# A change to a kernel

A Trainium2 kernel in Tile for eight cores. Each change is traced through the code before it is run; then its result is given, and at the end why.

## The inputs

From the reference program:

~~~python
D_MODEL = 1024
BATCH = 1
SEQ = 512
DEPTH = 1
D_MIX = D_MODEL
MOBA_HEADS = 8
MOBA_HEAD_DIM = 64
D_MOBA = MOBA_HEADS * MOBA_HEAD_DIM
GMLP_GROUPS = 8
GMLP_GROUP_DIM = 64
D_GMLP = GMLP_GROUPS * GMLP_GROUP_DIM
D_IN_PROJ = 3 * D_MOBA + 2 * D_GMLP
MOBA_BLOCK = 256
MOBA_TOPK = 3
Q_CHUNK = 128
GMLP_CHUNK = 128
NUM_BUCKETS = 32
REL_MAX_DISTANCE = 128
D_FF = -(-(8 * D_MODEL) // (3 * 256)) * 256
EPS = 1e-6
NEG = -1e9
kernel_name = 'hybrid_moba_chunked_gmlp_block'
_drawn_inputs = setup_float32
def setup_float32(seed: int = 0) -> dict:
    key = jax.random.key(0)
    ks = jax.random.split(key, 16)
    def nrm(k, shape, scale):
        return jax.random.normal(k, shape, jnp.float32) * scale
    return {
        'x': nrm(ks[0], (BATCH, SEQ, D_MODEL), 1.0),
        'rel_bias': nrm(ks[1], (NUM_BUCKETS, MOBA_HEADS), 0.3),
        'norm_mix': 1.0 + nrm(ks[2], (DEPTH, D_MODEL), 0.05),
        'w_in': nrm(ks[3], (DEPTH, D_MODEL, D_IN_PROJ), D_MODEL ** -0.5),
        'gmlp_ln_g': 1.0 + nrm(ks[4], (DEPTH, D_GMLP), 0.05),
        'gmlp_ln_b': nrm(ks[5], (DEPTH, D_GMLP), 0.02),
        'w_spatial': nrm(ks[6], (DEPTH, GMLP_GROUPS, GMLP_CHUNK, GMLP_CHUNK), GMLP_CHUNK ** -0.5),
        'b_spatial': 1.0 + nrm(ks[7], (DEPTH, GMLP_GROUPS, GMLP_CHUNK), 0.1),
        'out_norm_b': 1.0 + nrm(ks[8], (DEPTH, D_MOBA), 0.05),
        'out_norm_a': 1.0 + nrm(ks[9], (DEPTH, D_GMLP), 0.05),
        'w_out': nrm(ks[10], (DEPTH, D_MIX, D_MODEL), D_MIX ** -0.5),
        'norm_ffn': 1.0 + nrm(ks[11], (DEPTH, D_MODEL), 0.05),
        'w_gate': nrm(ks[12], (DEPTH, D_MODEL, D_FF), D_MODEL ** -0.5),
        'w_up': nrm(ks[13], (DEPTH, D_MODEL, D_FF), D_MODEL ** -0.5),
        'w_down': nrm(ks[14], (DEPTH, D_FF, D_MODEL), D_FF ** -0.5),
        'norm_final': 1.0 + nrm(ks[15], (D_MODEL,), 0.05),
    }
def setup_float32(seed=0):
    import zlib
    import numpy as np
    out = dict(_drawn_inputs(seed))
    spreads = {}
    factors = {'gmlp_ln_g': 3.917, 'gmlp_ln_b': 21.745}
    for name, (base, spread) in spreads.items():
        noise = np.random.default_rng([zlib.crc32(name.encode()), seed]).standard_normal(out[name].shape)
        drawn = base * np.exp(spread * noise) if base else spread * noise
        out[name] = __import__('jax').numpy.asarray(drawn.astype(out[name].dtype))
    for name, factor in factors.items():
        out[name] = (out[name] * factor).astype(out[name].dtype)
    return out
def setup_inputs():
    return {k: jnp.asarray(v).astype(jnp.bfloat16) for k, v in setup_float32(0).items()}
~~~

## The kernel

This version passes the check below.

~~~python
import math
from contextlib import ExitStack
import ml_dtypes
import numpy as np
import concourse.bass as bass
from concourse import mybir
from concourse.kernels.custom_comms.mesh import (
    tile_mesh_allgather_device,
    tile_mesh_alltoall_device,
)
ALU = mybir.AluOpType
ACT = mybir.ActivationFunctionType
AX = mybir.AxisListType
BF = mybir.dt.bfloat16
F32 = mybir.dt.float32
GROUPS = [list(range(8))]
ALL = ("core_a", "core_b", "hbm")
EPS = 1e-6
NEG = -1e9
def input_shard_spec():
    return {
        "rel_bias": (None, ALL),
        "gmlp_ln_g": (None, ALL),
        "gmlp_ln_b": (None, ALL),
        "w_spatial": (None, ALL, None, None),
        "b_spatial": (None, ALL, None),
        "w_gate": (None, None, ALL),
        "w_up": (None, None, ALL),
        "w_down": (None, ALL, None),
    }
def bucket_onehot():
    w = np.arange(640)
    dist = 511 - w
    n = np.maximum(dist, 0)
    nf = np.maximum(n, 16).astype(np.float32)
    large = 16 + (
        np.log(nf / np.float32(16)) / np.float32(math.log(128 / 16)) * np.float32(16)
    ).astype(np.int32)
    bucket = np.where(n < 16, n, np.minimum(large, 31))
    oh = np.zeros((33, 640), np.float32)
    oh[bucket, w] = 1.0
    oh[:, dist < 0] = 0.0
    oh[32, dist < 0] = NEG
    return oh.astype(ml_dtypes.bfloat16)
def const_bf16():
    c = np.zeros((128, 386), np.float32)
    p = np.arange(128)
    c[p, p] = 1.0
    c[p, 128 + 127 - p] = 1.0
    c[:, 256:384] = p[None, :] >= p[:, None]
    c[:64, 384] = 1.0 / 512
    c[64:, 385] = 1.0 / 512
    return c.astype(ml_dtypes.bfloat16)
def const_f32():
    p = np.arange(128)
    c = np.zeros((128, 160), np.float32)
    c[:, :128] = (p[:, None] % 32 == p[None, :] % 32) / 1024.0
    c[:, 128:] = (p[:, None] % 32 == np.arange(32)[None, :]) / 4.0
    return c
MT = [(0, 128), (128, 128), (256, 96)]
EXPSET = "exp_and_others"
def kernel(tc, ins, outs):
    nc = tc.nc
    out = outs[0]
    x = ins["x"][0]
    onehot_d = nc.inline_tensor(bucket_onehot(), name="bucket_onehot")
    cbf_d = nc.inline_tensor(const_bf16(), name="const_bf")
    cf_d = nc.inline_tensor(const_f32(), name="const_f")
    E = mybir.EngineType
    with ExitStack() as es:
        sb = es.enter_context(tc.sbuf_pool(name="sb", bufs=1))
        pp = es.enter_context(tc.psum_pool(name="pp", bufs=7))
        ps1 = es.enter_context(tc.psum_pool(name="ps1", bufs=1))
        es.enter_context(
            tc.manual_schedule(engines={E.PE, E.Activation, E.DVE, E.SP})
        )
        misc = ps1.tile([128, 512], F32, name="misc")
        def T(shape, dt, name):
            return sb.tile(shape, dt, name=name)
        def bank(name):
            return pp.tile([128, 512], F32, name=name, tag="bank")
        def small(name):
            return misc[:, 0:256]
        def mm(o, l, r, start=True, stop=True, **kw):
            nc.tensor.matmul(o, l, r, start=start, stop=stop, **kw)
        q2 = nc.scalar
        gq = nc.gpsimd
        xt = [T([128, 1024], BF, f"xt{i}") for i in range(4)]
        w_sb = T([128, 8, 320], BF, "w_sb")
        wv = ins["w_in"][0].rearrange("(k p) (c h j) -> p k c h j", p=128, c=5, h=8)
        def load_x(i):
            return (q2 if i < 2 else nc.sync).dma_start(out=xt[i][:], in_=x[128 * i : 128 * i + 128, :])
        load_x(0)
        cbf = T([128, 386], BF, "cbf")
        q2.dma_start(out=cbf[:, 0:128], in_=cbf_d[:, 0:128])
        load_x(1)
        nc.scalar.preload_act_table(ACT.Gelu_apprx_tanh)
        ident, anti, triu = cbf[:, 0:128], cbf[:, 128:256], cbf[:, 256:384]
        sel = cbf[:, 384:386]
        grows = T([8, 128], BF, "grows")
        gq.dma_start(out=grows[:], in_=ins["norm_mix"][0].rearrange("(k p) -> k p", p=128))
        tblc = T([33, 1], BF, "tblc")
        oh = T([33, 640], BF, "oh")
        gq.dma_start(out=tblc[0:32, :], in_=ins["rel_bias"][:, :])
        pid = nc.sync.partition_id()
        nc.sync.dma_start(out=oh[:], in_=onehot_d[:, :])
        def load_w(slot, c):
            nc.sync.dma_start(
                out=w_sb[:, :, 64 * slot : 64 * slot + 64],
                in_=wv[:, :, c, bass.ds(pid, 1), :].rearrange("p k o j -> p k (o j)"),
            )
        xr = [T([128, 256], BF, f"xr{h}") for h in range(2)]
        late = []
        def load_after(d, ins, reason):
            tc.add_manual_dep(
                d.ins, ins.name,
                mybir.DependencyInfo(mybir.DependencyClass.Sync, mybir.DependencyReason.DATA),
                reason=reason,
            )
        def load_late(o, i, ins_before=None):
            d = nc.sync.dma_start(out=o, in_=i)
            late.append(d.ins)
            depth = 4 if len(late) < 8 else 3
            if ins_before is not None:
                load_after(d, ins_before, "the exchange goes first")
            elif len(late) > depth:
                load_after(d, late[-1 - depth], "bound the loads in flight")
        rb = T([128, 5], BF, "rb")
        toep = T([128, 512], BF, "toep")
        dr = es.enter_context(tc.tile_pool(name="dr", bufs=1, space=bass.MemoryType.DRAM))
        rb_d = dr.tile([1, 640], BF, name="rb_d")
        def store_bias():
            nc.sync.dma_start(out=rb_d[:].rearrange("o (b p) -> p (o b)", p=128), in_=rb[:])
        def load_toep():
            src = rb_d[:]
            nc.sync.dma_start(out=toep[:], in_=bass.AP(src.tensor, src.offset, [[1, 128], [1, 512]]))
        growf = T([8, 128], BF, "growf")
        gfT = T([128, 8], F32, "gfT")
        gfin = T([128, 256], BF, "gfin")
        wo = T([128, 8, 1024], BF, "wo")
        wov = ins["w_out"][0].rearrange("(h r d) n -> h d r n", h=2, r=8)
        wg = T([128, 8, 352], BF, "wg")
        wu = T([128, 8, 352], BF, "wu")
        wd = T([128, 3, 1024], BF, "wd")
        def load_xr_piece(h, j):
            nc.sync.dma_start(
                out=xr[h][32 * j : 32 * j + 32, :],
                in_=x[bass.ds(pid * 32 + 256 * h, 32), 256 * j : 256 * j + 256],
            )
        def load_gain_piece(t, src, j):
            nc.sync.dma_start(
                out=t[32 * j : 32 * j + 32, :],
                in_=src[256 * j : 256 * j + 256].unsqueeze(0).broadcast_to([32, 256]),
            )
        def load_wo(n0, n1, ins_before=None):
            for n in range(n0, n1):
                r0, p = 2 * (n // 2), slice(64 * (n % 2), 64 * (n % 2) + 64)
                load_late(wo[p, r0 : r0 + 2, :], wov[n % 2, :, r0 : r0 + 2, :], ins_before)
                if n == 0:
                    load_small(1)
                elif 2 <= n < 4:
                    load_xr_piece(0, n - 2)
                elif n == 7:
                    load_xr_piece(0, 2)
                    load_xr_piece(0, 3)
        def load_ffn():
            load_small(len(small_loads))
            for k0 in range(0, 8, 4):
                for t, nm in ((wg, "w_gate"), (wu, "w_up")):
                    load_late(
                        t[:, k0 : k0 + 4, :],
                        ins[nm][0].rearrange("(k p) n -> p k n", p=128)[:, k0 : k0 + 4, :],
                    )
        identf = T([128, 128], F32, "identf")
        def load_last(ins_before):
            for m, (o, sz) in enumerate(MT):
                d = nc.sync.dma_start(out=wd[0:sz, m, :], in_=ins["w_down"][0, o : o + sz, :])
                if m == 0:
                    load_after(d, ins_before, "the exchange goes first")
                load_xr_piece(1, m)
            load_xr_piece(1, 3)
            for j in range(4):
                load_gain_piece(gfin, ins["norm_final"], j)
        wsp = T([128, 128], BF, "wsp")
        lnb = T([2, 64], BF, "lnb")
        rsb = T([2, 2, 128], BF, "rsb")
        nc.vector.memset(lnb[:], 1.0)
        lng = T([128, 64], BF, "lng")
        growo = T([8, 128], BF, "growo")
        cf = T([128, 160], F32, "cf")
        pair, selt = cf[:, 0:128], cf[:, 128:160]
        small_loads = [
            (cbf[:, 128:386], cbf_d[:, 128:386]),
            (wsp[:], ins["w_spatial"][0, 0]),
            (lng[:], ins["gmlp_ln_g"][0:1, :].broadcast_to([128, 64])),
            (cf[:], cf_d[:, :]),
        ]
        def load_rows():
            for o, i in (
                (growf[:], ins["norm_ffn"][0].rearrange("(k p) -> k p", p=128)),
                (growo[:, 0:64], ins["out_norm_b"][0].rearrange("(k p) -> k p", p=64)),
                (growo[:, 64:128], ins["out_norm_a"][0].rearrange("(k p) -> k p", p=64)),
            ):
                load_after(gq.dma_start(out=o, in_=i), pool_ins[-1], "the normalization goes first")
        def load_small(n):
            for _ in range(n):
                o, i = small_loads.pop(0)
                nc.sync.dma_start(out=o, in_=i)
        for o, i in (
            (lnb[0:1, :], ins["gmlp_ln_b"][0:1, :]),
            (rsb[1:2], ins["b_spatial"][0].unsqueeze(1).broadcast_to([1, 2, 128])),
        ):
            first = gq.dma_start(out=o, in_=i)
        for stream in ("s0", "s1", "y0", "y1", "h000", "h002", "h010", "h100", "h102", "h110", "z00", "z01", "z10", "z110", "z111", "o00", "o02", "o10", "o11", "o12", "o13"):
            tc.hold_ready_signals(GROUPS, first.ins, stream=stream)
        zero = T([128, 256], BF, "zero")
        nc.vector.memset(zero[:], 0.0)
        nhalf = T([128, 2], F32, "nhalf")
        nc.vector.memset(nhalf[:], -0.5)
        epst = T([128, 1], F32, "epst")
        nc.vector.memset(epst[:], EPS)
        onec = T([128, 1], BF, "onec")
        nc.vector.memset(onec[:], 1.0)
        ones = T([128, 128], BF, "ones")
        nc.vector.memset(ones[:], 1.0)
        nc.vector.memset(tblc[32:33, :], 1.0)
        v_sb = T([128, 4, 64], BF, "v_sb")
        def warm(n):
            ps = bank("warm")
            for _ in range(n):
                mm(ps[0:1, 0:256], zero[:, 0:1], zero[:])
        pool_ins = []
        def rsqrt_pool(name, src, n):
            t = T([128, n], F32, f"{name}_t")
            nc.vector.tensor_scalar(t[:], src, EPS, None, ALU.add)
            r = T([128, n], F32, f"{name}_r")
            pool_ins.append(nc.gpsimd.tensor_tensor(r[:], t[:], nhalf[:, 0:n], ALU.pow).ins)
            return r
        kT = T([64, 512], BF, "kT")
        gT = T([128, 8], F32, "gT")
        goT = T([128, 8], F32, "goT")
        st = [
            {"ms": T([128, 4], F32, f"ms{h}")} for h in range(2)
        ]
        def rel_bias_mm():
            bps = st[0]["bps"] = bank("bias")
            for b in range(5):
                mm(bps[:, b : b + 1], oh[:, 128 * b : 128 * b + 128], tblc[:])
        def mix_gain_mm():
            mm(misc[:, 8:16], grows[:], ident[0:8, 0:8])
        def bias_gain_out():
            nc.vector.tensor_copy(rb[:], misc[:, 0:5])
            nc.vector.tensor_copy(gT[:], misc[:, 8:16])
        def sq_act(i, part=None):
            w = 1024 if part is None else 512
            o = 0 if part is None else 512 * part
            junk = T([128, w], BF, f"junka{i}{part or 0}")
            st[i // 2]["sq_ins"] = nc.scalar.activation(
                junk[:], xt[i][:, o : o + w], ACT.Square, scale=1.0 / 32,
                accum_out=st[i // 2]["ms"][:, 2 * (part or 0) + i % 2 : 2 * (part or 0) + i % 2 + 1],
            ).ins
        def sq_dve(i, part):
            junk = T([128, 512], BF, f"junkb{i}{part}")
            o = 512 * part
            nc.vector.scalar_tensor_tensor(
                junk[:], xt[i][:, o : o + 512], 1.0 / 1024, xt[i][:, o : o + 512], ALU.mult, ALU.mult,
                accum_out=st[i // 2]["ms"][:, 2 * part + i % 2 : 2 * part + i % 2 + 1],
            )
        def x_rstd(h):
            s = st[h]
            s["rs"] = T([128, 2], F32, f"rs{h}")
            me = s["me"] = T([128, 2], F32, f"me{h}")
            if h == 0:
                nc.vector.tensor_scalar(me[:], s["ms"][:, 0:2], EPS, None, ALU.add)
            else:
                nc.vector.scalar_tensor_tensor(me[:], s["ms"][:, 0:2], EPS, s["ms"][:, 2:4], ALU.add, ALU.add)
            nc.gpsimd.tensor_tensor(s["rs"][:], me[:], nhalf[:], ALU.pow)
        def x_diag(h, cs=(0, 1)):
            s = st[h]
            if 0 in cs:
                s["dg"] = T([128, 2, 128], BF, f"dg{h}")
            for c in cs:
                nc.vector.tensor_scalar(
                    s["dg"][:, c, :], ident, s["rs"][:, c : c + 1], None, ALU.mult
                )
        def x_bcast(h):
            s = st[h]
            s["ps_rbc"] = bank(f"ps_rbc{h}")
            for c in range(2):
                mm(s["ps_rbc"][:, 128 * c : 128 * c + 128], ones[:], s["dg"][:, c, :])
        def x_bcast_out(h):
            s = st[h]
            s["rbc"] = T([128, 256], BF, f"rbc{h}")
            nc.scalar.copy(s["rbc"][:], s["ps_rbc"][:, 0:256])
        def transposes(h, c, khs=(0, 1)):
            if c == 0:
                st[h]["hT"] = T([128, 8, 256], BF, f"hT{h}")
            for kh in khs:
                ps = st[h][f"ps_t{c}{kh}"] = bank(f"ps_t{h}{c}{kh}")
                for k in range(4):
                    kk = 4 * kh + k
                    mm(ps[:, 128 * k : 128 * k + 128], xt[2 * h + c][:, 128 * kk : 128 * kk + 128], ident)
        def transposes_out(h, c, kh, on_act):
            hT = st[h]["hT"]
            psv = st[h][f"ps_t{c}{kh}"][:].rearrange("p (k t) -> p k t", k=4)
            if on_act:
                for k in range(4):
                    kk = 4 * kh + k
                    nc.scalar.activation(
                        hT[:, kk, 128 * c : 128 * c + 128], psv[:, k, :], ACT.Copy, scale=gT[:, kk : kk + 1]
                    )
            else:
                st[h]["hT_ins"] = nc.vector.tensor_tensor(
                    hT[:, 4 * kh : 4 * kh + 4, 128 * c : 128 * c + 128], psv,
                    gT[:, 4 * kh : 4 * kh + 4].unsqueeze(2).broadcast_to([128, 4, 128]), ALU.mult,
                ).ins
        def proj_tok(h, name, o, fill=None):
            hT = st[h]["hT"]
            ps = bank(f"ps_{name}{h}")
            for c in range(2):
                for k in range(8):
                    if k % 4 == 0 and fill:
                        fill(2 * c + k // 4)
                    mm(ps[:, 64 * c : 64 * c + 64], hT[:, k, 128 * c : 128 * c + 128], w_sb[:, k, o : o + 64],
                       k == 0, k == 7)
            st[h]["ps_" + name] = ps
        def proj_u(h, k0=0, k1=8):
            hT = st[h]["hT"]
            if k0 == 0:
                st[h]["ps_u"] = bank(f"ps_u{h}")
            for k in range(k0, k1):
                mm(st[h]["ps_u"][64:128, 0:256], w_sb[:, k, 128:192], hT[:, k, :], k == 0, k == 7,
                   tile_position=(0, 64))
        def proj_qk(h, k0=0, k1=8):
            hT = st[h]["hT"]
            if k0 == 0:
                st[h]["ps_qk"] = bank(f"ps_qk{h}")
            for k in range(k0, k1):
                mm(st[h]["ps_qk"][:, 0:256], w_sb[:, k, 0:128], hT[:, k, :], k == 0, k == 7)
        def ln_stats(h):
            s = st[h]
            gz2 = T([128, 2, 64], F32, f"gz2{h}")
            for c in range(2):
                if h == 0:
                    d = nc.vector.scalar_tensor_tensor(
                        gz2[:, c, :], s["gz"][:, c, :], 1.0 / 512, s["gz"][:, c, :], ALU.mult, ALU.mult,
                        accum_out=s["stt"][:, 2 + c : 3 + c],
                    )
                else:
                    d = nc.scalar.activation(
                        gz2[:, c, :], s["gz"][:, c, :], ACT.Square, scale=math.sqrt(1.0 / 512),
                        accum_out=s["stt"][:, 2 + c : 3 + c],
                    )
                if c == 0:
                    s["gz2_ins"] = d.ins
            sta = s["sta"] = T([128, 8, 4], F32, f"lnsta{h}")
            tile_mesh_allgather_device(
                tc, sta[:], s["stt"][:], "R p f -> S p R f", replica_groups=GROUPS, stream=f"s{h}"
            )
        def z_out(h):
            s = st[h]
            s["gz"] = T([128, 2, 64], F32, f"gz{h}")
            s["stt"] = T([128, 4], F32, f"lnst{h}")
            for c in range(2):
                nc.scalar.activation(
                    s["gz"][:, c, :], s["ps_z"][:, 64 * c : 64 * c + 64], ACT.Gelu_apprx_tanh,
                    scale=s["rs"][:, c : c + 1], accum_out=s["stt"][:, c : c + 1],
                )
        def u_scale(h):
            s = st[h]
            s["us"] = T([128, 256], F32, f"us{h}")
            nc.vector.tensor_tensor(
                s["us"][64:128, :], s["ps_u"][64:128, 0:256], s["rbc"][64:128, :], ALU.mult
            )
        def u_out(h):
            s = st[h]
            s["uT"] = T([128, 256], BF, f"uT{h}")
            nc.scalar.activation(s["uT"][64:128, :], s["us"][64:128, :], ACT.Gelu_apprx_tanh)
        GC = math.sqrt(2 / math.pi)
        GQ = math.sqrt(0.044715)
        class gelu_tanh_z:
            def __init__(self, h):
                self.s = st[h]
                self.x = self.s["ps_z"][:, 0:128]
                self.t = T([128, 128], F32, f"gezt{h}")
                self.k = T([128, 4], F32, f"gezk{h}")
                s = self.s
                s["gz"] = T([128, 2, 64], F32, f"gz{h}")
                s["stt"] = T([128, 4], F32, f"lnst{h}")
                s["eps"] = T([128, 2], F32, f"lneps{h}")
            def scales(self):
                s = self.s
                nc.vector.tensor_scalar(self.k[:, 0:2], s["rs"][:], GQ, None, ALU.mult)
                nc.vector.tensor_scalar(self.k[:, 2:4], s["rs"][:], GC, None, ALU.mult)
            def a(self):
                for c in range(2):
                    o = slice(64 * c, 64 * c + 64)
                    nc.scalar.activation(self.t[:, o], self.x[:, o], ACT.Square, scale=self.k[:, c : c + 1])
            def b(self):
                s = self.s
                nc.vector.scalar_tensor_tensor(self.t[:], self.t[:], 1.0, self.x, ALU.add, ALU.mult)
                nc.vector.tensor_scalar(s["eps"][:], s["me"][:], 4 * EPS, None, ALU.mult)
            def c(self):
                for c in range(2):
                    o = slice(64 * c, 64 * c + 64)
                    nc.scalar.activation(self.t[:, o], self.t[:, o], ACT.Tanh, scale=self.k[:, 2 + c : 3 + c])
            def d(self):
                s = self.s
                for c in range(2):
                    o = slice(64 * c, 64 * c + 64)
                    nc.vector.scalar_tensor_tensor(
                        s["gz"][:, c, :], self.t[:, o], 1.0, self.x[:, o], ALU.add, ALU.mult,
                        accum_out=s["stt"][:, c : c + 1],
                    )
        class gelu_tanh_u:
            def __init__(self, h):
                self.s = st[h]
                self.t = T([128, 256], F32, f"geut{h}")
            def a(self):
                self.x = self.s["us"][64:128, :]
                nc.scalar.activation(self.t[64:128, :], self.x, ACT.Square, scale=GQ)
            def b(self):
                t = self.t[64:128, :]
                nc.vector.scalar_tensor_tensor(t, t, 1.0, self.x, ALU.add, ALU.mult)
            def c(self):
                t = self.t[64:128, :]
                nc.scalar.activation(t, t, ACT.Tanh, scale=GC)
            def d(self):
                u = self.s["uT"] = T([128, 256], F32, "uT1")
                nc.vector.scalar_tensor_tensor(u[64:128, :], self.t[64:128, :], 1.0, self.x, ALU.add, ALU.mult)
        def q_out(h):
            s = st[h]
            qT = s["qT"] = T([64, 256], BF, f"qT{h}")
            nc.vector.scalar_tensor_tensor(
                qT[:], s["ps_qk"][0:64, 0:256], 0.125, s["rbc"][0:64, :], ALU.mult, ALU.mult
            )
        def k_out(h):
            s = st[h]
            nc.vector.tensor_tensor(
                kT[:, 256 * h : 256 * h + 256], s["ps_qk"][64:128, 0:256], s["rbc"][64:128, :], ALU.mult
            )
        def v_out(h):
            s = st[h]
            for c in range(2):
                nc.scalar.activation(
                    v_sb[:, 2 * h + c, :], s["ps_v"][:, 64 * c : 64 * c + 64], ACT.Copy, scale=s["rs"][:, c : c + 1]
                )
        def scores_bias(h, c):
            s = st[h]
            i = 2 * h + c
            n = 128 * (i + 1)
            ps = s[f"ps_s{c}"] = bank(f"ps_s{i}")[:, 0:n]
            mm(ps, anti, toep[:, 512 - n : 512], True, False)
        def scores_qk(h, c):
            s = st[h]
            n = 128 * (2 * h + c + 1)
            mm(s[f"ps_s{c}"], s["qT"][:, 128 * c : 128 * c + 128], kT[:, 0:n], False, True)
        def row_max(h, c):
            s = st[h]
            i = 2 * h + c
            nm = s[f"nm{c}"] = T([128, 1], F32, f"nm{i}")
            d = nc.vector.tensor_reduce(nm[:], s[f"ps_s{c}"], AX.X, ALU.max, negate=True)
            s["nm_ins"] = d.ins
        def softmax(h, c):
            s = st[h]
            i = 2 * h + c
            n = 128 * (i + 1)
            nm = s[f"nm{c}"]
            P = T([128, n], BF, f"P{i}")
            sm = T([128, 1], F32, f"sm{i}")
            nc.scalar.activation(P[:], s[f"ps_s{c}"], ACT.Exp, bias=nm[:], accum_out=sm[:])
            s[f"P{c}"], s[f"sm{c}"] = P, sm
        def p_recip(h, c):
            s = st[h]
            rs = s[f"rsm{c}"] = T([128, 1], F32, f"rsm{2 * h + c}")
            nc.vector.reciprocal(rs[:], s[f"sm{c}"][:])
        def p_diag(h, c):
            s = st[h]
            i = 2 * h + c
            rs = s[f"rsm{c}"]
            dg = T([128, 128], BF, f"dgp{i}")
            nc.vector.tensor_scalar(dg[:], ident, rs[:], None, ALU.mult)
            s[f"dgp{c}"] = dg
        def p_trans(h, c):
            s = st[h]
            i = 2 * h + c
            n = 128 * (i + 1)
            ps_p = bank(f"ps_p{i}")[:, 0:n]
            for b in range(i + 1):
                mm(ps_p[:, 128 * b : 128 * b + 128], s[f"P{c}"][:, 128 * b : 128 * b + 128], s[f"dgp{c}"][:])
            s[f"ps_p{c}"] = ps_p
        def p_out(h, c, copy):
            n = 128 * (2 * h + c + 1)
            st[h][f"PT{c}"] = T([128, n], BF, f"PT{2 * h + c}")
            copy(st[h][f"PT{c}"][:], st[h][f"ps_p{c}"])
        def pv(h, c):
            s = st[h]
            i = 2 * h + c
            if c == 0:
                s["ps_y"] = bank(f"ps_y{h}")
            for b in range(i + 1):
                mm(s["ps_y"][0:64, 128 * c : 128 * c + 128], v_sb[:, b, :],
                   s[f"PT{c}"][:, 128 * b : 128 * b + 128], b == 0, b == i)
        def y_out(h, copy):
            s = st[h]
            yv = s["ysend"][:].rearrange("p s t -> p (s t)")
            s["y_ins"] = copy(yv[0:64, :], s["ps_y"][0:64, 0:256]).ins
        def ln_sum(h):
            s = st[h]
            mv = s["mv"] = T([128, 4], F32, f"mv{h}")
            nc.vector.tensor_reduce(mv[:], s["sta"][:].rearrange("p r f -> p f r"), AX.X, ALU.add)
        def ln_mean(h):
            s = st[h]
            m2 = s["m2"] = T([128, 2], F32, f"m2{h}")
            nc.vector.scalar_tensor_tensor(
                m2[:], s["mv"][:, 0:2], 1.0 / (512 * 512), s["mv"][:, 0:2], ALU.mult, ALU.mult
            )
            mu = s["mu"] = T([128, 2], F32, f"mu{h}")
            nc.vector.tensor_scalar(mu[:], s["mv"][:, 0:2], 1.0 / 512, None, ALU.mult)
        def ln_var(h):
            s = st[h]
            var = s["var"] = T([128, 2], F32, f"var{h}")
            for c in range(2):
                nc.vector.scalar_tensor_tensor(
                    var[:, c : c + 1], s["mv"][:, 2 + c : 3 + c], s["m2"][:, c : c + 1], s["m2"][:, c : c + 1],
                    ALU.max, ALU.subtract,
                )
        def gmlp_rstd(h):
            s = st[h]
            if h == 0:
                s["rstd"] = rsqrt_pool("rstd0", s["var"][:], 2)
            else:
                nc.vector.tensor_tensor(s["var"][:], s["var"][:], s["eps"][:], ALU.add)
                s["rstd"] = T([128, 2], F32, "rstd1")
                nc.gpsimd.tensor_tensor(s["rstd"][:], s["var"][:], nhalf[:], ALU.pow)
        def gmlp_zb(h):
            s = st[h]
            mu = s["mu"]
            zb = T([128, 2, 64], BF, f"zb{h}")
            for c in range(2):
                nc.vector.scalar_tensor_tensor(
                    zb[:, c, :], s["gz"][:, c, :], mu[:, c : c + 1], lng[:], ALU.subtract, ALU.mult
                )
            s["zb"] = zb
        def gmlp_scale(h, cs=(0, 1)):
            s = st[h]
            if 0 in cs:
                s["wr"] = T([128, 2, 128], BF, f"wr{h}")
            for c in cs:
                nc.vector.tensor_scalar(s["wr"][:, c, :], wspT[:], s["rstd"][:, c : c + 1], None, ALU.mult)
        def mix_bias(h):
            mm(misc[64:128, 256:512], lnb[:], rsb[:].rearrange("p c t -> p (c t)"), True, False, tile_position=(0, 64))
        def gmlp_mix(h):
            s = st[h]
            s["ysend"] = T([128, 8, 32], BF, f"ysend{h}")
            for c in range(2):
                mm(misc[64:128, 256 + 128 * c : 384 + 128 * c], s["zb"][:, c, :], s["wr"][:, c, :],
                   False, c == 1, tile_position=(0, 64))
        def gmlp_out(h):
            s = st[h]
            yv = s["ysend"][:].rearrange("p s t -> p (s t)")
            if h == 0:
                nc.vector.tensor_tensor(yv[64:128, :], s["uT"][64:128, :], misc[64:128, 256:512], ALU.mult)
            else:
                nc.vector.scalar_tensor_tensor(
                    yv[64:128, :], s["uT"][64:128, :], 0.5, misc[64:128, 256:512], ALU.mult, ALU.mult
                )
        def send_y(h):
            s = st[h]
            Y = T([128, 8, 32], BF, f"Y{h}")
            tile_mesh_alltoall_device(tc, Y[:], s["ysend"][:], replica_groups=GROUPS, stream=f"y{h}")
            s["Y"] = Y
        def outproj_in(h):
            s = st[h]
            Y = s["Y"]
            Yg = T([128, 8, 32], BF, f"Yg{h}")
            nc.vector.tensor_tensor(
                Yg[:], Y[:], goT[:].unsqueeze(2).broadcast_to([128, 8, 32]), ALU.mult
            )
            sq = T([128, 8, 32], BF, f"sq{h}")
            nc.scalar.activation(sq[:], Y[:], ACT.Square)
            s.update(Yg=Yg, sq=sq)
        def outproj_norm(h):
            for r in range(8):
                for j in range(4):
                    mm(misc[32 * j : 32 * j + 32, 0:2], st[h]["sq"][:, r, :], sel, r == 0, r == 7,
                       tile_position=(0, 32 * j))
        def outproj_mm(h, r0=0, r1=8):
            s = st[h]
            if r0 == 0:
                s["psb"] = bank(f"psb{h}")
                s["psa"] = bank(f"psa{h}")
            for r in range(r0, r1):
                for j in range(4):
                    for hh, ps in ((0, s["psb"]), (1, s["psa"])):
                        mm(
                            ps[32 * j : 32 * j + 32, 0:256], s["Yg"][64 * hh : 64 * hh + 64, r, :],
                            wo[64 * hh : 64 * hh + 64, r, 256 * j : 256 * j + 256],
                            r == 0, r == 7, tile_position=(64 * hh, 32 * j),
                        )
        def x1_rab(h):
            s = st[h]
            s["rab"] = rsqrt_pool(f"rab{h}", misc[:, 0:2], 2)
        def x1_a(h, parts=(0, 1)):
            s = st[h]
            rab = s["rab"]
            if 0 in parts:
                s["x1t"] = T([128, 256], F32, f"x1t{h}")
                nc.vector.scalar_tensor_tensor(
                    s["x1t"][:], s["psb"][:, 0:256], rab[:, 0:1], xr[h][:], ALU.mult, ALU.add
                )
            if 1 in parts:
                x1b = s["x1b"] = T([128, 256], BF, f"x1b{h}")
                nc.vector.scalar_tensor_tensor(
                    x1b[:], s["psa"][:, 0:256], rab[:, 1:2], s["x1t"][:], ALU.mult, ALU.add
                )
                junk = T([128, 256], BF, f"junkx{h}")
                s["s1"] = T([128, 1], F32, f"s1{h}")
                nc.scalar.activation(junk[:], x1b[:], ACT.Square, accum_out=s["s1"][:])
        def x1_full(h):
            s = st[h]
            x1 = T([128, 256], F32, f"x1{h}")
            nc.vector.scalar_tensor_tensor(
                x1[:], s["psa"][:, 0:256], s["rab"][:, 1:2], s["x1t"][:], ALU.mult, ALU.add
            )
            s["x1"] = x1
        def x1_stat(h):
            s = st[h]
            mm(misc[:, 8:9], pair, s["s1"][:])
            s["r2"] = rsqrt_pool(f"r2{h}", misc[:, 8:9], 1)
        def x1_spread(h):
            s = st[h]
            s["ps_r2"] = bank(f"ps_r2{h}")
            mm(s["ps_r2"][:, 0:32], s["r2"][:].broadcast_to([128, 128]), selt)
        def x1_trans(h):
            s = st[h]
            s["ps_h"] = bank(f"ps_h{h}")
            for c in range(2):
                mm(s["ps_h"][:, 128 * c : 128 * c + 128], s["x1b"][:, 128 * c : 128 * c + 128], ident)
        def h2_gain(h, gs=(0, 1)):
            s = st[h]
            if 0 in gs:
                s["hg"] = [T([128, 4, 32], BF, f"hg{h}{g}") for g in range(2)]
            for g in gs:
                o = s["hg"][g]
                nc.vector.tensor_tensor(
                    o[:].rearrange("p (j c) t -> p c j t", c=2),
                    s["ps_h"][:, 0:256].rearrange("p (c j t) -> p c j t", c=2, j=4)[:, :, 2 * g : 2 * g + 2, :],
                    gfT[:].rearrange("p (j c) -> p c j", c=2)[:, :, 2 * g : 2 * g + 2]
                    .unsqueeze(3).broadcast_to([128, 2, 2, 32]),
                    ALU.mult,
                )
        def h2_out(h, gs=(0, 1)):
            s = st[h]
            if 0 in gs:
                s["H2"] = []
            for g in gs:
                h2 = T([128, 4, 32], BF, f"h2{h}{g}")
                nc.vector.tensor_tensor(
                    h2[:], s["hg"][g][:], s["ps_r2"][:, 0:32].unsqueeze(1).broadcast_to([128, 4, 32]), ALU.mult
                )
                n = 2 if g == 0 else 4
                for k in range(0, 4, n):
                    H2 = T([128, 8, 32 * n], BF, f"H2{h}{g}{k}")
                    tile_mesh_allgather_device(
                        tc, H2[:], h2[:, k : k + n, :].rearrange("p k t -> p (k t)"), "R p f -> S p R f",
                        replica_groups=GROUPS, stream=f"h{h}{g}{k}",
                    )
                    Hv = H2[:].rearrange("p r (k t) -> p k r t", k=n)
                    s["H2"] += [Hv[:, q] for q in range(n)]
        def gu_mm(h, m, gi, k0=0, k1=8):
            s = st[h]
            o, sz = MT[m]
            if gi == 0 and k0 == 0:
                s[f"ps_gu{m}"] = bank(f"ps_gu{h}{m}")
            ps = s[f"ps_gu{m}"]
            for k in range(k0, k1):
                x1n = s["H2"][k]
                if m < 2:
                    mm(ps[0:sz, 256 * gi : 256 * gi + 256], (wg, wu)[gi][:, k, o : o + sz], x1n, k == 0, k == 7)
                elif gi == 0:
                    for w, t in enumerate((wg, wu)):
                        mm(ps[64 * w : 64 * w + 64, 0:256], t[:, k, o : o + 64], x1n,
                           k == 0, k == 7, tile_position=(0, 64 * w))
                else:
                    for q in range(2):
                        for w, t in enumerate((wg, wu)):
                            p = 64 * q + 32 * w
                            mm(ps[p : p + 32, 256:384], t[:, k, o + 64 : o + 96], x1n[:, 4 * q : 4 * q + 4],
                               k == 0, k == 7, tile_position=(0, p))
        def gu_act(h, m):
            s = st[h]
            if m == 0:
                s["f"] = T([128, 3, 256], BF, f"f{h}")
            a = s[f"a{m}"] = T([128, 256], F32, f"a{h}{m}")
            ps = s[f"ps_gu{m}"]
            if m < 2:
                nc.scalar.activation(a[:], ps[:, 0:256], ACT.Silu)
                return
            nc.scalar.activation(a[0:64, :], ps[0:64, 0:256], ACT.Silu)
            for q in range(2):
                nc.scalar.activation(
                    a[64:96, 128 * q : 128 * q + 128], ps[64 * q : 64 * q + 32, 256:384], ACT.Silu
                )
        def gu_mul(h, m, parts=(0, 1)):
            s = st[h]
            a, f, ps = s[f"a{m}"], s["f"], s[f"ps_gu{m}"]
            if m < 2:
                nc.vector.tensor_tensor(f[:, m, :], a[:], ps[:, 256:512], ALU.mult)
                return
            if 0 in parts:
                nc.vector.tensor_tensor(f[0:64, m, :], a[0:64, :], ps[64:128, 0:256], ALU.mult)
            if 1 in parts:
                for q in range(2):
                    t = slice(128 * q, 128 * q + 128)
                    nc.vector.tensor_tensor(
                        f[64:96, m, t], a[64:96, t], ps[64 * q + 32 : 64 * q + 64, 256:384], ALU.mult
                    )
        def gu_out(h, m):
            gu_act(h, m)
            gu_mul(h, m)
        def gate_up(h, m):
            gu_mm(h, m, 0)
            gu_mm(h, m, 1)
            gu_out(h, m)
        def down_mm(h, c, n, ds, ms, per=2):
            s = st[h]
            if 0 in ds and 0 in ms:
                s[f"ps_d{c}{n}"] = bank(f"ps_d{h}{c}{n}")
            ps = s[f"ps_d{c}{n}"]
            for d in ds:
                dt = 2 * (n * per + d) + c
                for m in ms:
                    o, sz = MT[m]
                    mm(ps[:, 256 * d : 256 * d + 256], wd[0:sz, m, 128 * dt : 128 * dt + 128],
                       s["f"][0:sz, m, :], m == 0, m == 1)
        def down_out(h, c, n, per=2, split=False):
            s = st[h]
            if split:
                if n % 2 == 0:
                    s[f"zs{c}{n // 2}"] = T([128, 8, 2, 32], BF, f"zs{h}{c}{n // 2}")
                dst = s[f"zs{c}{n // 2}"][:, :, n % 2 : n % 2 + 1, :]
            else:
                if n == 0:
                    s[f"zs{c}"] = T([128, 8, 4, 32], BF, f"zs{h}{c}")
                dst = s[f"zs{c}"][:, :, n * per : n * per + per, :]
            s["zs_ins"] = (nc.scalar.copy if n % 2 == int(split) else nc.vector.tensor_copy)(
                dst.rearrange("p s d t -> p d s t"),
                s[f"ps_d{c}{n}"][:, 0 : 256 * per].rearrange("p (d s t) -> p d s t", d=per, s=8),
            ).ins
        def send_z(h, c, g=None):
            s = st[h]
            name = f"{h}{c}" + ("" if g is None else str(g))
            src = s["zs" + name[1:]]
            Z = s["Z" + name[1:]] = T([128, 8, 128 if g is None else 64], BF, f"Z{name}")
            tile_mesh_alltoall_device(
                tc, Z[:], src[:].rearrange("p s d t -> p s (d t)"), replica_groups=GROUPS, stream=f"z{name}"
            )
        ALL = (0, 2, 1)
        def down_begin(h, n0=0, n1=4):
            for n in range(n0, n1):
                down_mm(h, 0, n, (0,), (0, 2), 1)
        def down_first(h, between=None):
            for n in range(4):
                if n == 2 and between:
                    between()
                down_mm(h, 0, n, (0,), (1,), 1)
            for n in range(4):
                down_out(h, 0, n, 1)
        def down_last(h):
            for g in range(2):
                for n in (2 * g, 2 * g + 1):
                    down_mm(h, 1, n, (0,), ALL, 1)
                    down_out(h, 1, n, 1, split=True)
                send_z(h, 1, g)
        def down(h, c, per=2):
            for n in range(4 // per):
                if n == 0:
                    down_mm(h, c, n, (0,), (1,), per)
                down_mm(h, c, n, range(n == 0, per), ALL, per)
                down_out(h, c, n, per)
            send_z(h, c)
        def sum_z(h, c, g=None):
            s = st[h]
            if not g:
                s[f"ps_x{c}"] = bank(f"ps_x{h}{c}")
            ps = s[f"ps_x{c}"]
            if h == 1 and not g:
                mm(ps[:, 0:128], identf[:], s["x1"][:, 128 * c : 128 * c + 128], True, False)
            js = range(4) if g is None else (2 * g, 2 * g + 1)
            Z = s[f"Z{c}" + ("" if g is None else str(g))]
            if h == 0:
                for j in js:
                    mm(ps[32 * j : 32 * j + 32, 0:128], s[f"Zs{c}"][:, 32 * j : 32 * j + 32], identf[:],
                       tile_position=(0, 32 * j))
                return
            for r in range(8):
                for n, j in enumerate(js):
                    mm(ps[32 * j : 32 * j + 32, 0:128], Z[:, r, 32 * n : 32 * n + 32], ident,
                       False, r == 7, tile_position=(0, 32 * j))
        def add_z(c):
            s = st[0]
            zs = s[f"Zs{c}"] = T([128, 128], F32, f"Zs{c}")
            nc.vector.tensor_reduce(zs[:], s[f"Z{c}"][:].rearrange("p r f -> p f r"), AX.X, ALU.add)
        def final_x(h, c):
            s = st[h]
            if c == 0:
                if h == 0:
                    s["x2"] = T([128, 256], F32, f"x2{h}")
                s["s2"] = T([128, 2], F32, f"s2{h}")
                s["junk2"] = T([128, 256], BF, f"junkf{h}")
                s["xg"] = T([128, 256], F32, f"xg{h}")
            o = slice(128 * c, 128 * c + 128)
            x2 = s[f"ps_x{c}"][:, 0:128]
            if h == 0:
                nc.vector.tensor_tensor(s["x2"][:, o], x2, s["x1"][:, o], ALU.add)
                x2 = s["x2"][:, o]
            nc.scalar.activation(s["junk2"][:, o], x2, ACT.Square, accum_out=s["s2"][:, c : c + 1])
            nc.vector.tensor_tensor(s["xg"][:, o], x2, gfin[:, o], ALU.mult)
            if h == 0 and c == 1:
                s["ss"] = T([128, 1], F32, f"ss{h}")
                nc.vector.tensor_tensor(s["ss"][:], s["s2"][:, 0:1], s["s2"][:, 1:2], ALU.add)
        def final_stat(h):
            s = st[h]
            ps = bank(f"ps_f{h}")
            if h == 0:
                mm(ps[:, 0:1], pair, s["ss"][:])
                s["r3"] = rsqrt_pool(f"r3{h}", ps[:, 0:1], 1)
            else:
                for c in range(2):
                    mm(ps[:, 0:1], pair, s["s2"][:, c : c + 1], c == 0, c == 1)
                s["r3"] = T([128, 1], F32, f"r3{h}")
                nc.scalar.activation(s["r3"][:], ps[:, 0:1], ACT.Abs_reciprocal_sqrt, bias=epst[:])
        def final_out(h, j0=0, j1=4):
            s = st[h]
            if j0 == 0:
                s["o"] = T([128, 256], BF, f"o{h}")
                s["O"] = T([128, 8, 256], BF, f"O{h}")
                s["stores"] = []
            o, O = s["o"], s["O"]
            p = slice(32 * j0, 32 * j1)
            if h == 0:
                nc.vector.tensor_scalar(o[p], s["xg"][p], s["r3"][p], None, ALU.mult)
            else:
                nc.vector.tensor_scalar(o[0:64], s["xg"][0:64], s["r3"][0:64], None, ALU.mult)
                nc.scalar.activation(o[64:128], s["xg"][64:128], ACT.Copy, scale=s["r3"][64:128])
            ov = out[0, 256 * h : 256 * h + 256, :].rearrange("(r t) n -> t r n", r=8)
            step = 2 if h == 0 else 1
            for j in range(j0, j1, step):
                q = slice(32 * j, 32 * j + 32 * step)
                tile_mesh_allgather_device(
                    tc, O[q], o[q], "R p f -> S p R f", replica_groups=GROUPS, stream=f"o{h}{j}"
                )
            s["stores"] += [
                (ov[:, :, 256 * j : 256 * j + 256], O[32 * j : 32 * j + 32, :, :]) for j in range(j0, j1)
            ]
        def store_out(h, j0=0, j1=4, ins_before=None):
            for n, (o, i) in enumerate(st[h]["stores"][j0:j1]):
                d = nc.sync.dma_start(out=o, in_=i)
                if ins_before is not None and n == 0:
                    load_after(d, ins_before, "the last exchanges go first")
        dcopy, acopy = nc.vector.tensor_copy, nc.scalar.copy
        load_w(4, 4)
        load_w(2, 3)
        load_w(0, 0)
        warm(13)
        mix_gain_mm()
        transposes(0, 0)
        rel_bias_mm()
        sq_act(0)
        nc.scalar.copy(rb[:], st[0]["bps"][:, 0:5])
        load_w(1, 1)
        store_bias()
        load_x(2)
        load_w(3, 2)
        load_small(2)
        load_toep()
        nc.vector.tensor_copy(gT[:], misc[:, 8:16])
        transposes(0, 1)
        sq_act(1)
        transposes_out(0, 0, 0, False)
        transposes_out(0, 0, 1, False)
        transposes_out(0, 1, 0, False)
        x_rstd(0)
        transposes_out(0, 1, 1, False)
        warm(8)
        proj_tok(0, "z", 256)
        x_diag(0)
        z_out(0)
        x_bcast(0)
        x_bcast_out(0)
        ln_stats(0)
        load_after(load_x(3), st[0]["gz2_ins"], "the exchange goes first")
        load_wo(0, 7)
        proj_u(0)
        u_scale(0)
        u_out(0)
        nc.scalar.preload_act_table_set(EXPSET)
        ln_sum(0)
        ln_mean(0)
        ln_var(0)
        gmlp_rstd(0)
        load_rows()
        proj_qk(0)
        scores_bias(0, 0)
        scores_bias(0, 1)
        q_out(0)
        k_out(0)
        scores_qk(0, 0)
        scores_qk(0, 1)
        wspT = T([128, 128], BF, "wspT")
        mm(misc[:, 16:144], wsp[:], ident)
        proj_tok(0, "v", 192)
        sq_act(2, 0)
        row_max(0, 0)
        softmax(0, 0)
        row_max(0, 1)
        softmax(0, 1)
        nc.vector.tensor_tensor(wspT[:], misc[:, 16:144], triu, ALU.mult)
        mm(misc[0:1, 144:272], onec[:], wspT[:])
        v_out(0)
        p_recip(0, 0)
        p_diag(0, 0)
        gmlp_scale(0, (0,))
        p_recip(0, 1)
        p_diag(0, 1)
        gmlp_scale(0, (1,))
        gmlp_zb(0)
        p_trans(0, 0)
        transposes(1, 0)
        p_trans(0, 1)
        p_out(0, 0, acopy)
        nc.scalar.copy(rsb[0:1], misc[0:1, 144:272].unsqueeze(1).broadcast_to([1, 2, 128]))
        p_out(0, 1, acopy)
        transposes(1, 1, (0,))
        mix_bias(0)
        sq_act(2, 1)
        transposes_out(1, 0, 0, False)
        gmlp_mix(0)
        pv(0, 0)
        pv(0, 1)
        transposes(1, 1, (1,))
        gmlp_out(0)
        y_out(0, acopy)
        send_y(0)
        load_wo(7, 8, st[1]["hT_ins"])
        load_ffn()
        sq_act(3, 0)
        sq_act(3, 1)
        transposes_out(1, 0, 1, False)
        transposes_out(1, 1, 0, False)
        warm(3)
        def fill_z(i):
            if i == 1:
                gps = bank("gains")
                mm(gps[:, 0:8], growo[:], ident[0:8, 0:8])
                mm(gps[:, 8:16], growf[:], ident[0:8, 0:8])
                nc.vector.tensor_copy(goT[:], gps[:, 0:8])
                nc.vector.tensor_copy(gfT[:], gps[:, 8:16])
                outproj_in(0)
                transposes_out(1, 1, 1, False)
                warm(1)
            elif i == 2:
                warm(2)
            elif i == 3:
                outproj_norm(0)
                x1_rab(0)
                outproj_mm(0)
        proj_tok(1, "z", 256, fill_z)
        x_rstd(1)
        gz = gelu_tanh_z(1)
        x1_a(0, (0,))
        gz.scales()
        gz.a()
        x1_a(0, (1,))
        x_diag(1)
        proj_u(1)
        proj_qk(1, 0, 3)
        x1_trans(0)
        gz.b()
        gz.c()
        h2_gain(0, (0,))
        x1_stat(0)
        x_bcast(1)
        x_bcast_out(1)
        h2_gain(0, (1,))
        proj_qk(1, 3, 8)
        gz.d()
        ln_stats(1)
        q_out(1)
        scores_bias(1, 0)
        def spread(i):
            if i == 1:
                x1_spread(0)
                h2_out(0, (0,))
                k_out(1)
                h2_out(0, (1,))
                scores_bias(1, 1)
        proj_tok(1, "v", 192, spread)
        mix_bias(1)
        scores_qk(1, 0)
        scores_qk(1, 1)
        gu = gelu_tanh_u(1)
        u_scale(1)
        gu.a()
        row_max(1, 0)
        softmax(1, 0)
        row_max(1, 1)
        softmax(1, 1)
        load_last(st[1]["nm_ins"])
        v_out(1)
        ln_sum(1)
        p_recip(1, 0)
        ln_mean(1)
        p_diag(1, 0)
        ln_var(1)
        gmlp_rstd(1)
        p_recip(1, 1)
        p_diag(1, 1)
        gu.b()
        gmlp_zb(1)
        gmlp_scale(1)
        gu_mm(0, 0, 0, 0, 4)
        gu_mm(0, 2, 0, 0, 4)
        gu_mm(0, 0, 0, 4, 6)
        p_trans(1, 0)
        p_out(1, 0, acopy)
        gu.c()
        gu.d()
        gu_mm(0, 0, 0, 6, 8)
        gu_mm(0, 0, 1, 0, 3)
        p_trans(1, 1)
        p_out(1, 1, acopy)
        nc.scalar.preload_act_table(ACT.Silu)
        gu_mm(0, 0, 1, 3, 8)
        gmlp_mix(1)
        pv(1, 0)
        pv(1, 1)
        gmlp_out(1)
        y_out(1, dcopy)
        send_y(1)
        gu_out(0, 0)
        gu_mm(0, 2, 0, 4, 8)
        gu_mm(0, 2, 1)
        gu_mm(0, 1, 0, 0, 6)
        outproj_in(1)
        x1_full(0)
        outproj_norm(1)
        x1_rab(1)
        gu_out(0, 2)
        outproj_mm(1)
        gu_mm(0, 1, 0, 6, 8)
        gu_mm(0, 1, 1)
        x1_a(1)
        down_begin(0, 0, 1)
        x1_trans(1)
        down_begin(0, 1, 2)
        h2_gain(1)
        x1_stat(1)
        gu_out(0, 1)
        down_begin(0, 2, 4)
        down_mm(0, 1, 0, (0,), (0, 2))
        def h2_last():
            x1_spread(1)
            h2_out(1)
        down_first(0, h2_last)
        send_z(0, 0)
        x1_full(1)
        nc.vector.tensor_copy(identf[:], ident)
        down(0, 1)
        gu_mm(1, 0, 0, 0, 4)
        gu_mm(1, 2, 0, 0, 4)
        gu_mm(1, 0, 0, 4, 8)
        gu_mm(1, 0, 1)
        add_z(0)
        add_z(1)
        gu_out(1, 0)
        gu_mm(1, 2, 0, 4, 8)
        gu_mm(1, 2, 1)
        gu_act(1, 2)
        sum_z(0, 0)
        final_x(0, 0)
        sum_z(0, 1)
        final_x(0, 1)
        gu_mul(1, 2)
        gu_mm(1, 1, 0)
        gu_mm(1, 1, 1)
        final_stat(0)
        gu_out(1, 1)
        final_out(0, 0, 2)
        down_begin(1)
        down_first(1)
        send_z(1, 0)
        down_last(1)
        final_out(0, 2, 4)
        nc.scalar.preload_act_table(ACT.Abs_reciprocal_sqrt)
        sum_z(1, 0)
        final_x(1, 0)
        store_out(0, 0, 4, st[1]["zs_ins"])
        sum_z(1, 1, 0)
        sum_z(1, 1, 1)
        final_x(1, 1)
        final_stat(1)
        final_out(1)
        store_out(1)
~~~

## The check

Each version is built for the chip and then run in the instruction-level simulator with its race detector on. The run must end, and the outputs must be finite and agree with the reference within bounds. A version can fail by a data race, a semaphore race, a deadlock, NaN or inf, wrong values, a read of memory that it has not written, or a refusal by the build. The simulator fills memory that was never written with NaN and refuses most reads of bytes that still belong to an earlier tile. Tile gives a tile its slot at its first write; tiles of one tag take their slots in the order in which the code first writes them, while other ready work may be reordered; a deadlock over slots is found when the kernel is built.

## Change 1, to the kernel above

~~~diff
--- before.py
+++ after.py
@@ -791,7 +791,7 @@
             Z = s[f"Z{c}" + ("" if g is None else str(g))]
             if h == 0:
                 for j in js:
-                    mm(ps[32 * j : 32 * j + 32, 0:128], s[f"Zs{c}"][:, 32 * j : 32 * j + 32], identf[:],
+                    mm(ps[32 * j : 32 * j + 32, 0:128], s[f"Zs{c}"][:, 32 * j : 32 * j + 32], ident,
                        tile_position=(0, 32 * j))
                 return
             for r in range(8):
@@ -800,8 +800,9 @@
                        False, r == 7, tile_position=(0, 32 * j))
         def add_z(c):
             s = st[0]
-            zs = s[f"Zs{c}"] = T([128, 128], F32, f"Zs{c}")
-            nc.vector.tensor_reduce(zs[:], s[f"Z{c}"][:].rearrange("p r f -> p f r"), AX.X, ALU.add)
+            zs = s[f"Zs{c}"] = T([128, 128], BF, f"Zs{c}")
+            with nc.allow_low_precision(reason="the sum is rounded to bf16 once, for its transposes"):
+                nc.vector.tensor_reduce(zs[:], s[f"Z{c}"][:].rearrange("p r f -> p f r"), AX.X, ALU.add)
         def final_x(h, c):
             s = st[h]
             if c == 0:
~~~

### Trace

1. Hunk 1, `sum_z`, branch `h == 0`: the moving operand changes from `identf[:]` (F32 [128,128]) to `ident` (`cbf[:, 0:128]`, BF). The output stays `ps[32j:32j+32, 0:128]` in the bank `ps_x00` or `ps_x01`. Hunk 2, `add_z`: `Zs{c}` goes from F32 to BF [128,128], and the `tensor_reduce` is wrapped in `nc.allow_low_precision(reason=...)`. No tag, semaphore or stream changes.

2. Dtype pairing of the matmul. The stationary operand is `s[f"Zs{c}"][:, 32j:32j+32]`, now BF [128,32]; the moving operand is `ident`, BF [128,128]. Both are bf16, so there is no mix of fp32 with bf16. Before, both were F32. The two hunks change together, and the only other use of `identf` is `mm(ps[:, 0:128], identf[:], s["x1"]...)` for h == 1, where `x1` is F32. That pair is untouched, and `identf` is still written by `nc.vector.tensor_copy(identf[:], ident)` before it.

3. Is the output shape right? out = lhsT.T @ rhs: [128,32].T @ [128,128] gives [32,128], written to partitions 32j to 32j+31, columns 0 to 127, F32. For j=0 the tile position is (0,0), for j=1 (0,32), for j=3 (0,96). Each contracts K=128 rows from partition 0. The column tile equals the output's start partition. `start` and `stop` default to True, so each matmul has first_mm over its own quadrant; four quadrants, four groups, none interleaved in one quadrant. This closes.

4. Is `ident` written before the read? `q2.dma_start(out=cbf[:, 0:128], in_=cbf_d[:, 0:128])` fills it at the start; `cbf[:, 128:386]` is filled later by `load_small`, in disjoint columns. `ident` has been used by `transposes(0, 0)` since early on. No later write touches columns 0 to 127, so no new hazard arises.

5. Is `Zs{c}` fully written? The reduce reads `Z{c}` as [128, 8, 128], rearranged to "p f r", reduces r (8) and leaves [128,128], which matches `zs[:]`. `add_z(0)` and `add_z(1)` come before `sum_z(0, 0)` and `sum_z(0, 1)`. The names `Zs0` and `Zs1` are kept, each a separate tile in the `sb` pool with bufs=1. The footprint falls from 512 to 256 bytes per partition each, so space cannot become the failure.

6. Does the builder's low-precision check refuse a BF output of an add reduction? The call is placed inside `with nc.allow_low_precision(reason=...)`. The name appears nowhere else in the kernel, so whether the method exists on `nc` rests on the library; its form, a context manager with a reason, is that of a waiver for exactly such a check. Within it a `tensor_reduce` of bf16 input to bf16 output is an ordinary VectorE operation. The Trainium skill states that VectorE computes in FP32 internally, so the eight terms accumulate in fp32 and one rounding takes place on the write. SBUF allows bf16 writes; the 4-byte write rule concerns PSUM only.

7. `tensor_reduce` runs on DVE under `manual_schedule`; its place in the DVE queue does not change, nor that of the PE matmuls. Could the speed of bf16 matmuls expose a race? Tile derives semaphores from tile accesses, and the accesses are the same: DVE write of `Zs`, PE read of `Zs`, PE write of `ps_x`, DVE and ACT reads of `ps_x` in `final_x`. The order written for the PE, ACT, DVE and SP queues is unchanged, so no wait cycle is added, and the tiles of the bank tag take its seven slots in the same order of first writes.

8. Values. The sum of eight partial FFN down outputs is rounded to bf16: relative error at most 2^-9. Each `zs` part was already rounded to bf16 in `down_out`, with eight such errors in the sum. Multiplying by an exact identity in fp32 accumulation adds none. `x2 = ps + x1` with `x1` F32, then the normalization and a bf16 output, whose rounding is of the same size relative to the whole x2. With FFN output of order one or less against x1 of order one or more, the added error is about as large as the final rounding. It touches the first half of the tokens only.

9. Other consumers: `final_x(0, c)` reads `ps[:, 0:128]` in F32, not changed. `sum_z(1, ...)` uses `Z` directly with bf16 `ident`, not `Zs`. For h == 1, `add_z` is not called.

10. Weighing: the riskiest new access is the bf16 reduction output, closed by the `allow_low_precision` block and the single fp32-to-bf16 rounding; the matmul operands agree in dtype. No race, cycle or unwritten read arises. The forecast is that the version passes, with a small residue for the builder's acceptance of the waiver.

Verdict before the run: it passes the check (chance of passing: 93 in 100).

### Result

The version passed the check.

## Why change 1 passed

A near version was refused by the build:

~~~text
ValueError: Not accumulating in float32! This might be a precision bug. Fix or silence `with nc.allow_low_precision(reason=...):`
~~~

From that version to this one:

~~~diff
--- before.py
+++ after.py
@@ -802,5 +802,6 @@
             s = st[0]
             zs = s[f"Zs{c}"] = T([128, 128], BF, f"Zs{c}")
-            nc.vector.tensor_reduce(zs[:], s[f"Z{c}"][:].rearrange("p r f -> p f r"), AX.X, ALU.add)
+            with nc.allow_low_precision(reason="the sum is rounded to bf16 once, for its transposes"):
+                nc.vector.tensor_reduce(zs[:], s[f"Z{c}"][:].rearrange("p r f -> p f r"), AX.X, ALU.add)
         def final_x(h, c):
             s = st[h]
~~~

The place where it could most easily have broken is the build. `add_z` now reduces with `ALU.add` into `zs`, a BF tile. The near version has the same BF `zs` but a bare `nc.vector.tensor_reduce(...)`, and the build refused it: "Not accumulating in float32! This might be a precision bug." The only lines that differ put that call inside `with nc.allow_low_precision(reason=...)`, the waiver that the message itself names. The rule comes from the message; it is a builder's check on the output dtype.

The numbers hold apart from that. The Trainium skill's VectorE page gives the engine FP32 internal compute, so the eight terms of `Z{c}` are likely rounded once, when the bf16 result is written to SBUF; no run shows that separately.

The matmul in `sum_z` stays consistent because both hunks move together: `Zs{c}` and `ident` are both BF, and the output `ps` remains F32. `ident` is columns 0 to 127 of `cbf`, loaded by `q2.dma_start(out=cbf[:, 0:128], in_=cbf_d[:, 0:128])`; the later load covers `cbf[:, 128:386]` only. The second half's `identf` and `s["x1"]` pair, both F32, is not touched.

On a chip. No chip run of this version is shown, and a pass in the simulator leaves that open.

The trace in hindsight. The forecast was right. Step 6 decided it: it found the low-precision check and the block that silences it. Its doubt whether `allow_low_precision` exists on `nc` was a guess from the form of the call; the near version's message and the pass settle it.

Step 7 is false in "the accesses are the same" and in "DVE and ACT reads of `ps_x`": the matmul in `sum_z` now reads `ident` in place of `identf`, and for h == 0 only the DVE add reads `ps_x`, since the `ACT.Square` reads the SBUF copy `s["x2"]`. The finding stands, because Tile follows these accesses too.

Step 8's bound of 2^-9 is false: bf16 keeps eight significant bits, so one rounding can err by up to 2^-8. Its size of the added error was an estimate; the pass settles that it is within the bounds. The other recounted numbers hold: eight terms, 512 to 256 bytes per partition, four row pieces of 32.

To carry over. When the output of an add reduction is narrowed to bf16, check that the call stands inside `nc.allow_low_precision(reason=...)`, and that the other operand of each matmul reading the result has changed dtype with it.
